# A change to a kernel

A Trainium2 kernel in raw Bass. Each change is traced through the code before it is run; then its result is given, and at the end why.

## The inputs

From the reference program:

~~~python
D_MODEL = 1024
BATCH = 1
SEQ = 1024
DEPTH = 2
N_EVEN = (DEPTH + 1) // 2
N_ODD = DEPTH // 2
HEAD_DIM = 64
EPS = 1e-6
A_WIDTH = D_MODEL // 2
A_EXPAND = 128
A_HEADS = A_WIDTH // A_EXPAND
A_HEAD_V = A_WIDTH // A_HEADS
A_CHUNK = 32
B_WIDTH = D_MODEL - A_WIDTH
B_HEADS = B_WIDTH // HEAD_DIM
DILATED_PATTERNS = ((128, 1), (512, 4), (2048, 16))
B_QBLOCK = 128
EVEN_IN = 4 * A_WIDTH + 3 * B_WIDTH
C_HEADS = D_MODEL // HEAD_DIM
C_KV_HEADS = 4
C_GROUP = C_HEADS // C_KV_HEADS
C_KV_WIDTH = C_KV_HEADS * HEAD_DIM
CMP_LEN = 32
CMP_STRIDE = 16
CMP_HIDDEN = 2 * HEAD_DIM
SLC_BLOCK = 64
SLC_TOPN = 8
SLC_QBLOCK = 32
WIN = 512
WIN_QBLOCK = 128
ODD_IN = D_MODEL + 6 * C_KV_WIDTH + 3 * C_HEADS
D_FF = -(-8 * D_MODEL // (3 * 256)) * 256
kernel_name = 'hybrid_hgrn2_dilated_nsa_trunk'
_drawn_inputs = setup_inputs
def setup_inputs(seed: int = 0) -> dict:
    key = jax.random.key(seed)
    ks = jax.random.split(key, 20)
    def nrm(k, shape, scale):
        return jax.random.normal(k, shape, jnp.float32) * scale
    def gain(k, shape):
        return 1.0 + 0.02 * jax.random.normal(k, shape, jnp.float32)
    return {
        'x': nrm(ks[0], (BATCH, SEQ, D_MODEL), 1.0),
        'attn_norm': gain(ks[1], (DEPTH, D_MODEL)),
        'ffn_norm': gain(ks[2], (DEPTH, D_MODEL)),
        'hy_w_in': nrm(ks[3], (N_EVEN, D_MODEL, EVEN_IN), D_MODEL ** -0.5),
        'hy_lb_logits': nrm(ks[4], (N_EVEN, A_WIDTH), 0.1),
        'hy_o_gain': gain(ks[5], (N_EVEN, A_WIDTH)),
        'hy_q_gain': gain(ks[6], (N_EVEN, HEAD_DIM)),
        'hy_k_gain': gain(ks[7], (N_EVEN, HEAD_DIM)),
        'hy_w_out': nrm(ks[8], (N_EVEN, D_MODEL, D_MODEL), D_MODEL ** -0.5),
        'nsa_w_in': nrm(ks[9], (N_ODD, D_MODEL, ODD_IN), D_MODEL ** -0.5),
        'nsa_q_gain': gain(ks[10], (N_ODD, HEAD_DIM)),
        'nsa_k_gain': gain(ks[11], (N_ODD, 3, HEAD_DIM)),
        'nsa_cmp_pe': nrm(ks[12], (N_ODD, 2, CMP_LEN, HEAD_DIM), 0.1),
        'nsa_cmp_w1': nrm(ks[13], (N_ODD, 2, CMP_LEN * HEAD_DIM, CMP_HIDDEN), (CMP_LEN * HEAD_DIM) ** -0.5),
        'nsa_cmp_w2': nrm(ks[14], (N_ODD, 2, CMP_HIDDEN, HEAD_DIM), CMP_HIDDEN ** -0.5),
        'nsa_w_out': nrm(ks[15], (N_ODD, D_MODEL, D_MODEL), D_MODEL ** -0.5),
        'ffn_w_gate': nrm(ks[16], (DEPTH, D_MODEL, D_FF), D_MODEL ** -0.5),
        'ffn_w_up': nrm(ks[17], (DEPTH, D_MODEL, D_FF), D_MODEL ** -0.5),
        'ffn_w_down': nrm(ks[18], (DEPTH, D_FF, D_MODEL), D_FF ** -0.5),
    }
def setup_inputs(seed=0):
    import zlib
    import numpy as np
    out = dict(_drawn_inputs(seed))
    spreads = {}
    factors = {'attn_norm': 3.107,
     'ffn_norm': 2.864,
     'hy_o_gain': 5.926,
     'hy_q_gain': 8.0,
     'hy_k_gain': 8.0,
     'nsa_q_gain': 8.0,
     'nsa_k_gain': 8.0}
    for name, (base, spread) in spreads.items():
        noise = np.random.default_rng([zlib.crc32(name.encode()), seed]).standard_normal(out[name].shape)
        drawn = base * np.exp(spread * noise) if base else spread * noise
        out[name] = __import__('jax').numpy.asarray(drawn.astype(out[name].dtype))
    for name, factor in factors.items():
        out[name] = (out[name] * factor).astype(out[name].dtype)
    return out
~~~

## The kernel

This version passes the check below. Parts that the changes do not touch are left out, as marked.

~~~python
import math
from contextlib import ExitStack
import concourse.bass as bass
import numpy as np
from concourse import mybir
F32 = mybir.dt.float32
F32R = mybir.dt.float32r
I32 = mybir.dt.int32
ALU = mybir.AluOpType
ACT = mybir.ActivationFunctionType
AX = mybir.AxisListType
P = 128
SEQ = 1024
DM = 1024
TT = SEQ // P
KD = DM // P
# ... lines 17 to 20 left out
BANK = 512
A_WIDTH = DM // 2
# ... lines 23 to 26 left out
KV_HEADS = 4
# ... lines 28 to 33 left out
SLC = 64
# ... lines 35 to 38 left out
class Stage:
    def __init__(self, nc, name):
        self.nc, self.name, self.ctx, self.sems = nc, name, ExitStack(), []
# ... lines 42 to 44 left out
    def __exit__(self, *e):
        done = self.ctx.__exit__(*e)
# ... lines 47 to 50 left out
    def sb(self, name, shape, dt=F32):
        return self.ctx.enter_context(self.nc.sbuf_tensor(f"{self.name}_{name}", shape, dt))
    def ps(self, name, shape, dt=F32):
        return self.ctx.enter_context(self.nc.psum_tensor(f"{self.name}_{name}", shape, dt))
    def sem(self, name):
        self.sems.append(self.nc.alloc_semaphore(f"{self.name}_{name}"))
        return self.sems[-1]
# ... lines 58 to 61 left out
def load_stage(nc, x, x_sb, ident):
    with Stage(nc, "load") as st:
# ... lines 64 to 66 left out
        def _(sp):
            sp.dma_start(x_sb[:], x.rearrange("o (t p) d -> p (o t) d", p=P)).then_inc(x_in, 16)
# ... lines 69 to 75 left out
def transpose_stage(nc, name, src, dst, gains, ident, norm):
    dst_hi, dst_lo = dst
    scaled = norm or gains
    with Stage(nc, name) as st:
# ... lines 80 to 92 left out
        def _(sp):
            if gains:
                sp.wait_ge(gain_set, 1)
                for g, lo, hi in gains:
                    row = g.rearrange("(o d) -> o d", o=1)
                    sp.dma_start(gain[:, lo:hi], row.to_broadcast([P, hi - lo])).then_inc(gain_in, 16)
# ... lines 99 to 103 left out
        def _(act):
# ... lines 105 to 112 left out
            for m in range(2 * TT):
                t, k0 = m // 2, (m % 2) * 4
                act.wait_ge(tr_done, m + 1)
                nc.scalar.activation(dst_hi[:, k0:k0 + 4, t * P:(t + 1) * P],
                                     tr[:, m % 4, :].rearrange("p (k c) -> p k c", c=P), ACT.Copy).then_inc(hi_done, 1)
        @block.vector
        def _(dve):
            if norm:
                dve.wait_ge(ss_done, TT)
                nc.vector.tensor_scalar(ms[:], ss[:], 1.0 / DM, EPS, ALU.mult, ALU.add).then_inc(ms_done, 1)
# ... lines 123 to 127 left out
            for t in range(TT + 1):
# ... lines 129 to 136 left out
                for half in range(2 if t else 0):
                    m = 2 * (t - 1) + half
                    k0 = half * 4
                    dve.wait_ge(hi_done, m + 1)
                    nc.vector.tensor_tensor(dst_lo[:, k0:k0 + 4, (t - 1) * P:t * P],
                                            tr[:, m % 4, :].rearrange("p (k c) -> p k c", c=P),
                                            dst_hi[:, k0:k0 + 4, (t - 1) * P:t * P].bitcast(F32), ALU.subtract).then_inc(lo_done, 1)
        @block.tensor
        def _(pe):
            for t in range(TT):
                if scaled:
                    pe.wait_ge(h_done, t + 1)
                for half in range(2):
                    m = 2 * t + half
                    if m >= 4:
                        pe.wait_ge(lo_done, m - 3)
                    for k in range(4):
                        kk = half * 4 + k
                        rows = h[:, t % 2, :] if scaled else src[:, t, :]
                        ins = nc.tensor.transpose(tr[:, m % 4, k * P:(k + 1) * P], rows[:, kk * P:(kk + 1) * P],
                                                  ident[:])
                    ins.then_inc(tr_done, 1)
def linear_stage(nc, name, lhsT, w, groups, width, dst_dram=None, add_to=None):
    kt, NG, G = sum(groups), len(groups), max(groups)
    cols = w.shape[1]
    n_chunks = cols // width
    start = [sum(groups[:g]) for g in range(NG)]
    to_dram = dst_dram is not None
    with Stage(nc, name) as st:
        raw = st.sb("raw", [P, 2, G, width])
        w_hi = st.sb("w_hi", [P, 2, G, width], F32R)
        w_lo = st.sb("w_lo", [P, 2, G, width], F32R)
        out = st.sb("out", [P, TT, width]) if to_dram else None
        acc = st.ps("acc", [P, TT, BANK])
        w_in = [st.sem(f"w_in{s}") for s in range(2)]
# ... lines 172 to 176 left out
        else:
            xc = add_to[:, :, :].rearrange("p t (c n) -> p t c n", n=width)
        block = st.block()
        def all_chunks(eng, step):
            step(0, True, n_chunks == 1)
            if n_chunks > 2:
                with eng.Fori(1, n_chunks - 1) as c:
# ... lines 184 to 186 left out
        def order(c, last):
            return [(c, g) for g in range(1, NG)] + ([] if last else [(c + 1, 0)])
        @block.sync
        def _(sp):
            def load(c, g, ahead=0):
                k0 = start[g]
                chunk = wc[:, k0:k0 + groups[g], ahead:, :][:, :, bass.ds(c, 1), :]
                sp.dma_start(raw[:, g % 2, 0:groups[g], :], chunk.rearrange("p k o n -> p k (o n)"))\
                    .then_inc(w_in[g % 2], 16)
            load(0, 0)
            load(0, 1)
            def chunk(c, first, last):
                for g in range(NG):
                    n = g + 2
                    if n >= NG and last:
# ... lines 202 to 204 left out
                    load(c, n % NG, n // NG)
            all_chunks(sp, chunk)
        @block.scalar
        def _(act):
            def split(c, g, first):
                act.wait_ge(w_in[g % 2], c * (16 * (NG // 2)) + 16 * (g // 2 + 1))
                if g >= 2:
                    act.wait_ge(used, c * (NG - 1) + g - 1)
                elif not first and g == 1:
                    act.wait_ge(acc_done, c * TT)
                elif not first:
                    act.wait_ge(used, c * (NG - 1))
                nc.scalar.activation(w_hi[:, g % 2, 0:groups[g], :], raw[:, g % 2, 0:groups[g], :], ACT.Copy)\
                    .then_inc(hi_done, 1)
            def chunk(c, first, last):
                for cc, g in order(c, last):
                    split(cc, g, first and g > 0)
                if to_dram:
                    if not first:
                        act.wait_ge(y_out, c * 16)
                    for t in range(TT):
                        act.wait_ge(acc_done, c * TT + t + 1)
                        nc.scalar.activation(out[:, t, :], acc[:, t, 0:width], ACT.Copy).then_inc(acc_free, 1)
            split(0, 0, True)
            all_chunks(act, chunk)
        @block.vector
        def _(dve):
            def split(c, g):
                dve.wait_ge(hi_done, c * NG + g + 1)
                nc.vector.tensor_tensor(w_lo[:, g % 2, 0:groups[g], :], raw[:, g % 2, 0:groups[g], :],
                                        w_hi[:, g % 2, 0:groups[g], :].bitcast(F32), ALU.subtract).then_inc(lo_done, 1)
            def chunk(c, first, last):
                for cc, g in order(c, last):
                    split(cc, g)
                if not to_dram:
                    for t in range(TT):
                        dve.wait_ge(acc_done, c * TT + t + 1)
                        xs = xc[:, t, bass.ds(c, 1), :].rearrange("p o n -> p (o n)")
                        nc.vector.tensor_tensor(xs, acc[:, t, 0:width], xs, ALU.add).then_inc(acc_free, 1)
            split(0, 0)
            all_chunks(dve, chunk)
        @block.tensor
        def _(pe):
            def chunk(c, first, last):
                for g in range(NG):
                    pe.wait_ge(lo_done, c * NG + g + 1)
                    for k in range(start[g], start[g] + groups[g]):
                        for t in range(TT):
                            if k == 0 and not first:
                                pe.wait_ge(acc_free, c * TT + t + 1 - TT)
                            x_hi, x_lo = (x[:, k, t * P:(t + 1) * P] for x in lhsT)
                            r_hi, r_lo = (x[:, g % 2, k - start[g], :] for x in (w_hi, w_lo))
                            nc.tensor.matmul(acc[:, t, 0:width], x_hi, r_hi, start=k == 0, stop=False)
                            nc.tensor.matmul(acc[:, t, 0:width], x_hi, r_lo, start=False, stop=False)
                            ins = nc.tensor.matmul(acc[:, t, 0:width], x_lo, r_hi, start=False, stop=k == kt - 1)
                            if k == kt - 1:
                                ins.then_inc(acc_done, 1)
                    if g < NG - 1:
                        ins.then_inc(used, 1)
            all_chunks(pe, chunk)
        @block.gpsimd
        def _(pool):
            def store(c, first, last):
                pool.wait_ge(acc_free, (c + 1) * TT)
                pool.dma_start(dc[:, :, bass.ds(c, 1), :].rearrange("p t o n -> p t (o n)"), out[:]).then_inc(y_out, 16)
# ... lines 270 to 312 stand in the diff
                            for half in range(2):
                                end = k == KD - 1 and w is w_lo
                                ins = nc.tensor.matmul(acc[:, m, half, :], w[:, m, k, :],
                                                       h[:, k, half * HALF:(half + 1) * HALF],
# ... lines 317 to 374 stand in the diff
    NL = len(LEVELS)
    BLK = SEQ // D8
    CB = P // D8
    width = [D8 - s for s in range(D8)]
    off = [BLK * sum(width[:s]) for s in range(D8 + 1)]
    TINY = 2.0 ** -64
    with Stage(nc, "hg") as st:
        qf = st.sb("qf", [P, 2, 2, TT, P])
        v = st.sb("v", [P, 2, TT, V])
        lb0 = st.sb("lb0", [P, HEADS])
        lbs = st.sb("lbs", [P, 6, HEADS])
        f = st.sb("f", [P, SEQ])
        q = st.sb("q", [P, SEQ])
        k = st.sb("k", [P, SEQ])
        b = st.sb("b", [P, SEQ])
        reset = st.sb("reset", [P, SEQ])
        qb2 = st.sb("qb", [P, 2, SEQ])
        decay2 = st.sb("decay", [P, 2, TT])
        kl2 = st.sb("kl", [P, 2, SEQ])
        lev2 = st.sb("lev", [P, 2, NL, SEQ])
        near2 = st.sb("near", [P, 2, off[D8]])
        pick = st.sb("pick", [P, D8, P])
        m_lev = st.sb("m_lev", [P, NL, P])
        m_near = st.sb("m_near", [P, P])
        sm = st.sb("sm", [P, 2, NL + 1, P])
        kt = st.sb("kt", [P, 2, P])
        state = st.sb("state", [P, 2, V])
        ps_tr = st.ps("ps_tr", [P, 2, BANK])
        ps_l = st.ps("ps_l", [P, 2, BANK])
        ps_n = st.ps("ps_n", [P, 1, BANK])
        ps_kb = st.ps("ps_k", [P, 1, BANK])
        ps_ub = st.ps("ps_u", [P, 1, BANK])
        ps_o = st.ps("ps_o", [P, 1, BANK])
# ... lines 408 to 429 left out
        def _(sp):
            with nc.allow_non_contiguous_dma(reason="a bound per partition"):
                sp.dma_start(lb0[:], lb_logits.rearrange("o (h k) -> k (o h)", k=P)).then_inc(lb_in, 16)
            def load_qf(it, x):
                for n, src in enumerate((f_cols, q_cols)):
                    sp.dma_start(qf[:, x, n, :, :], src[:, :, bass.ds(it, 1), x, :].rearrange("p t o v -> p t (o v)")).then_inc(qf_in[x], 16)
            def load_v(it, x):
                sp.dma_start(v[:, x, :, :], v_cols[:, :, bass.ds(it, 1), x, :].rearrange("p t o v -> p t (o v)")).then_inc(v_in[x], 16)
# ... lines 438 to 440 left out
            with sp.Fori(1, HEADS // 2) as it:
# ... lines 442 to 447 left out
        def _(pool):
# ... lines 449 to 456 left out
            for n, h in enumerate(LEVELS):
# ... lines 458 to 461 left out
            for n, h in enumerate(LEVELS):
# ... lines 463 to 469 left out
            for n, h in enumerate(LEVELS):
# ... lines 471 to 475 left out
        def heads(eng, prepare, chunk, tail):
            for part in range(TT):
                prepare(0, 0, part)
            def body(it, last):
                for x in range(2):
                    for c in range(TT):
# ... lines 482 to 484 left out
                        elif not last:
                            prepare(it + 1, 0, c)
                    tail(it, x)
            with eng.Fori(0, HEADS // 2 - 1) as it:
# ... lines 489 to 545 left out
        def _(act):
# ... lines 547 to 574 left out
            def take(it, x, c):
                dst = mixed[:, :, 0:A_WIDTH].rearrange("p t (i x v) -> p t i x v", x=2, v=V)
                act.wait_ge(o_done, (it * 2 + x) * TT + c + 1)
                nc.scalar.activation(dst[:, c, bass.ds(it, 1), x, :].rearrange("p o v -> p (o v)"),
                                     ps_o[:, 0, 0:V], ACT.Copy).then_inc(o_taken, 1)
            def chunk(it, x, c):
# ... lines 581 to 584 left out
                nc.scalar.activation(kt[:, c % 2, :], ps_k, ACT.Copy).then_inc(kt_done, 1)
# ... lines 586 to 589 left out
        def _(dve):
            dve.wait_ge(lb_in, 16)
            nc.vector.tensor_tensor(lbs[:, 0, :], lb0[:], lb0[:], ALU.subtract).then_inc(lb_step, 1)
# ... lines 593 to 597 left out
            nc.vector.tensor_tensor(lbs[:, 4, :], lbs[:, 3, :], lbs[:, 3, :], ALU.subtract).then_inc(lb_step, 1)
            dve.wait_ge(lb_step, 4)
            nc.vector.tensor_scalar(lbs[:, 5, :], lbs[:, 4, :], -1.0, 1.0, ALU.mult, ALU.add).then_inc(lb_step, 1)
            dve.wait_ge(lb_step, 5)
            dve.wait_ge(setup, 7 + 2 * NL)
            def prepare(it, x, part):
# ... lines 604 to 615 left out
                if part == 0:
                    dve.wait_ge(sig_done, head * 2 + 1)
                    nc.vector.tensor_scalar(f[:], f[:], one_lb, lb, ALU.mult, ALU.add).then_inc(f_done, 1)
                    dve.wait_ge(f_done, head * 2 + 1)
                    nc.vector.tensor_scalar(k[:], f[:], -1.0, 1.0, ALU.mult, ALU.add).then_inc(k_done, 1)
# ... lines 621 to 625 left out
                elif part == 2:
                    dve.wait_ge(lf_done, head + 1)
                    nc.vector.tensor_tensor_scan(b[:], reset[:], f[:], 0.0, ALU.mult, ALU.add).then_inc(b_done, 1)
                    dve.wait_ge(b_done, head + 1)
                    b3 = b[:].rearrange("p (c t) -> p c t", t=P)
                    nc.vector.tensor_tensor(kl.rearrange("p (c t) -> p c t", t=P), b3[:, :, P - 1:P].to_broadcast([P, TT, P]), b3,
                                            ALU.subtract).then_inc(diff_done, 1)
                    for n, h in enumerate(LEVELS):
# ... lines 634 to 637 left out
                        nc.vector.tensor_tensor(to_right, right, middle, ALU.subtract).then_inc(diff_done, 1)
# ... lines 639 to 671 left out
            def chunk(it, x, c):
# ... lines 673 to 681 left out
                else:
                    dve.wait_ge(state_done, head * (TT - 1) + c)
                    nc.vector.scalar_tensor_tensor(state[:, (c + 1) % 2, :], state[:, c % 2, :], decay2[:, x, c:c + 1], ps_u,
                                                   ALU.mult, ALU.add).then_inc(state_done, 1)
            heads(dve, prepare, chunk, lambda it, x: None)
    hgrn_out_stage(nc, proj, mixed)
def hgrn_out_stage(nc, proj, mixed):
    HEADS, V = A_HEADS, A_WIDTH // A_HEADS
    with Stage(nc, "hgo") as st:
        g = st.sb("g", [P, TT, A_WIDTH])
        sg = st.sb("sg", [P, TT, A_WIDTH])
# ... lines 693 to 704 left out
        def _(act):
            nc.scalar.activation(sq[:], o, ACT.Square).then_inc(sq_done, 1)
            act.wait_ge(g_in, 16)
            nc.scalar.activation(sg[:], g[:], ACT.Sigmoid).then_inc(sg_done, 1)
# ... lines 709 to 711 left out
        def _(dve):
# ... lines 713 to 716 left out
            nc.vector.tensor_scalar(ms[:], ss[:], 1.0 / V, EPS, ALU.mult, ALU.add).then_inc(norm, 1)
            dve.wait_ge(sg_done, 1)
            nc.vector.tensor_tensor(sg[:], sg[:], g[:], ALU.mult).then_inc(silu_done, 1)
# ... lines 720 to 728 left out
def heads_stage(nc, name, src, quads, ident):
    Q = 4
    whole = [n for n, q in enumerate(quads) if q[1] is not None]
    in_parts = [n for n, q in enumerate(quads) if q[2] is not None]
    with Stage(nc, name) as st:
        raw = st.sb("raw", [P, 2, TT, Q, HD])
# ... lines 735 to 770 left out
        def _(pool):
# ... lines 772 to 792 left out
            def store(n):
                dst, parts = quads[n][1:3]
# ... lines 795 to 807 left out
            for s in range(2):
                if any(n % 2 == s for n in whole):
                    pool.wait_ge(outT_out[s], 16 * sum(n % 2 == s for n in whole))
            if in_parts:
                pool.wait_ge(parts_out, 32 * len(in_parts))
        def take(eng, who, n):
            if n - 2 in whole:
                eng.wait_ge(outT_out[n % 2], 16 * sum(x % 2 == n % 2 for x in whole if x < n))
# ... lines 816 to 819 left out
            for t in range(who, TT, 2):
                eng.wait_ge(tr_done, n * TT + t + 1)
                to, of = outT[:, n % 2, :, t * P:(t + 1) * P], tr[:, t, :].rearrange("r (h c) -> r h c", c=P)
                if who == 0:
                    nc.scalar.activation(to, of, ACT.Copy, scale=gsc[:, n:n + 1]).then_inc(taken[0], 1)
# ... lines 825 to 827 left out
        def _(act):
            for n in range(len(quads) + 1):
                if n < len(quads) and n in normed:
# ... lines 831 to 834 left out
                    nc.scalar.activation(sq[:], raw[:, n % 2, :, :, :], ACT.Square).then_inc(sq_done, 1)
# ... lines 836 to 839 left out
                if n - 1 in in_parts:
# ... lines 841 to 845 left out
                    nc.scalar.activation(out_hi[:], outT[:, (n - 1) % 2, :, :], ACT.Copy).then_inc(hi_done, 1)
        @block.vector
        def _(dve):
# ... lines 849 to 852 left out
            for n in range(len(quads) + 1):
                if n < len(quads):
                    s = n % 2
                    dve.wait_ge(raw_in[s], 16 * (n // 2 + 1))
                    if n in normed:
# ... lines 858 to 862 left out
                        nc.vector.tensor_scalar(ms[:], ss[:], 1.0 / HD, EPS, ALU.mult, ALU.add).then_inc(ms_done, 1)
# ... lines 864 to 873 left out
                    else:
                        nc.vector.tensor_copy(tok[:, s, :, :, 0:HD].rearrange("p t h d -> p (t h) d"),
                                              raw[:, s, :, :, :].rearrange("p t h d -> p (t h) d")).then_inc(tok_done, 1)
# ... lines 877 to 893 left out
def bias_parts_stage(nc, name, bias, rows, cols, ident):
    with Stage(nc, name) as st:
# ... lines 896 to 898 left out
        hi, lo = cols
        @block.tensor
        def _(pe):
            for d in range(TT):
                at = SEQ - (d + 1) * P
                nc.tensor.transpose(tr[:, d // 4, (d % 4) * P:(d % 4 + 1) * P], bias[:, at:at + P], ident[:]).then_inc(tr_done, 1)
        @block.scalar
        def _(act):
            nc.scalar.activation(rows[:], bias[:], ACT.Copy)
            act.wait_ge(tr_done, TT)
            nc.scalar.activation(hi[:], tr[:, :, :].rearrange("p a b -> p (a b)"), ACT.Copy).then_inc(hi_done, 1)
# ... lines 910 to 915 left out
    def __init__(self, kT, v, group, rows, cols, at, span, gate0=0, selected=False):
        self.kT, self.v, self.group, self.rows, self.cols, self.at = kT, v, group, rows, [c for c in cols if c is not None], at
# ... lines 918 to 927 left out
def attention_stage(nc, name, n_heads, qT, branches, mixed, col0, ident, gates=None, selT=None):
    NB = len(branches)
    S = 4
# ... lines 931 to 938 left out
    U = len(units)
    chunks, of_unit = [], []
    for u, (_, _, br, strip) in enumerate(units):
# ... lines 942 to 947 left out
    for u, (_, _, br, strip) in enumerate(units):
# ... lines 949 to 958 left out
    R = 6
# ... lines 960 to 962 left out
    with Stage(nc, name) as st:
# ... lines 964 to 1014 left out
        def ahead(it, c, last):
            return [(it, c)] if c < C else [] if last else [(it + 1, c - C)]
        def ended(it, c, first):
# ... lines 1018 to 1029 left out
        def _(sp):
# ... lines 1031 to 1039 left out
            def load_k(it, s):
                hi, lo = kv_of(it, s)[0]
# ... lines 1042 to 1055 left out
            with sp.Fori(1, ROUNDS) as it:
                for done, load, s in reload:
                    sp.wait_ge(pv_done, it * C + done - C)
# ... lines 1059 to 1077 left out
        def _(pe):
            pe.wait_ge(setup, 7)
            def maxima(it, m):
# ... lines 1081 to 1088 left out
                parts = [(qa[:, hh, i * P:(i + 1) * P], kc[:, s, j * P:(j + w) * P], 0, w)]
                for pos, n in branches[br].runs([i - j - x for x in range(w)]):
                    at = SEQ - (i - j - pos + 1) * P
# ... lines 1092 to 1096 left out
            def scores(it, c):
# ... lines 1098 to 1106 left out
                parts = [(kb[:, s, key], qb[:, hh, tok], 0, w), (ka[:, s, key], qa[:, hh, tok], 0, w),
                         (minus_one[:], shift[:, u % 2, t0 * P:(t0 + w) * P], 0, w)]
                for pos, n in branches[br].runs([i - j for i in range(i0, i1 + 1)]):
                    at = (i0 + pos - j) * P
# ... lines 1111 to 1142 left out
            def body(it, first, last):
                for c in range(C):
                    todo = events(maxima_at, it, c, last)
                    half = (len(todo) + 1) // 2
# ... lines 1147 to 1159 left out
        def _(act):
            nc.scalar.activation(ident_r[:], ident[:], ACT.Copy).then_inc(setup, 1)
            act.wait_ge(block_row, 3)
            for s in range(SETS):
                for to in (ka, kc):
                    zero = 1.0 if branches[0 if per_head else s].selected else 0.0
                    nc.scalar.activation(to[HD:P, s, :], base[HD:P, :], ACT.Copy, scale=zero).then_inc(setup, 1)
            def exps(it, c):
                w = (chunks[c][3] - chunks[c][2] + 1) * P
                act.wait_ge(s_done, it * C + c + 1)
                if not cold(it, c, R):
                    act.wait_ge(lo_done, it * C + c - R + 1)
                nc.scalar.activation(pr[:, c % R, 0:w], ps_s[:, c % RB, 0:w], ACT.Exp).then_inc(p_done, 1)
            def high(it, c):
                w = (chunks[c][3] - chunks[c][2] + 1) * P
                act.wait_ge(p_done, it * C + c + 1)
                if not cold(it, c, R):
                    act.wait_ge(pv_done, it * C + c - R + 1)
                nc.scalar.activation(p_hi[:, c % R, 0:w], pr[:, c % R, 0:w], ACT.Copy).then_inc(hi_done, 1)
            def evacuate(it, u):
# ... lines 1180 to 1182 left out
                nc.scalar.activation(oT[:, u % 2, :], ps_o[:, u % 2, :], ACT.Copy).then_inc(oT_done, 1)
            def split(it, s):
                act.wait_ge(v_in[s], it * 16 + 16)
                nc.scalar.activation(v_hi[:, s, :, 0:HD], v_raw[:, s, :, :], ACT.Copy).then_inc(v_hi_done, 1)
# ... lines 1187 to 1204 left out
        def _(dve):
# ... lines 1206 to 1210 left out
            def maximum(it, m):
                u, x, _, w, half = pieces[m]
# ... lines 1213 to 1219 left out
            def low(it, c):
                w = (chunks[c][3] - chunks[c][2] + 1) * P
                dve.wait_ge(hi_done, it * C + c + 1)
                nc.vector.tensor_tensor(p_lo[:, c % R, 0:w], pr[:, c % R, 0:w], p_hi[:, c % R, 0:w].bitcast(F32),
                                        ALU.subtract).then_inc(lo_done, 1)
            def output(it, u):
                _, hh, br, strip = units[u]
                done = (it * U + u) * links
                tiles = mixed[:, strip * S:(strip + 1) * S, col0:col0 + n_heads * HD]
# ... lines 1229 to 1233 left out
                dve.wait_ge(step, done + 1)
# ... lines 1235 to 1241 left out
                dve.wait_ge(step, done + 2)
# ... lines 1243 to 1246 left out
            def split(it, s):
                dve.wait_ge(v_hi_done, it * SETS + s + 1)
                nc.vector.tensor_tensor(v_lo[:, s, :, 0:HD], v_raw[:, s, :, :], v_hi[:, s, :, 0:HD].bitcast(F32),
                                        ALU.subtract).then_inc(v_lo_done, 1)
# ... lines 1251 to 1268 left out
def compress_stage(nc, kvT, pe, w1, w2, k_gain, gate_cols, kcT, vc, gates, ident):
    G = KV_HEADS
    NW = N_CMP
    with Stage(nc, "cmp") as st:
# ... lines 1273 to 1299 left out
        def _(sp):
            sp.dma_start(pes[:], pe.rearrange("v l d -> (v l) d")).then_inc(pe_in, 16)
            for v in range(2):
                sp.dma_start(w1s[:, v, :, :], w1[v, :, :].rearrange("(l d) h -> d l h", d=HD)).then_inc(in_sem, 16)
                sp.dma_start(w2s[:, v, :], w2[v, :, :]).then_inc(in_sem, 16)
                sp.dma_start(t_in[:, v, :, :], kvT[v * G:(v + 1) * G, 0:HD, :].rearrange("g r t -> r g t")).then_inc(in_sem, 16)
# ... lines 1306 to 1348 left out
        def _(act):
            act.wait_ge(bias_ready, 2)
            nc.scalar.activation(pb[:], ps_b[:, :, 0:1].rearrange("p v o -> p (v o)"), ACT.Copy).then_inc(pb_done, 1)
            act.wait_ge(pb_done, 1)
            for v in range(2):
                act.wait_ge(hid_ready, v + 1)
                nc.scalar.activation(hid[:, v, :], ps_h[:, v, 0:G * NW], ACT.Silu, bias=pb[:, v:v + 1]).then_inc(hid_done, 1)
# ... lines 1356 to 1363 left out
        def _(dve):
# ... lines 1365 to 1367 left out
            nc.vector.tensor_reduce(ss[:], sq[:], AX.X, ALU.add).then_inc(norm, 1)
            dve.wait_ge(norm, 1)
            nc.vector.tensor_scalar(ms[:], ss[:], 1.0 / HD, EPS, ALU.mult, ALU.add).then_inc(norm, 1)
# ... lines 1371 to 1382 left out
def select_stage(nc, qT, kcT, vc, gates, sel, mixed, ident):
# ... lines 1384 to 1389 left out
    with Stage(nc, "sel") as st:
# ... lines 1391 to 1420 left out
        def _(sp):
            def load(it, x):
                for j in range(J):
                    sp.dma_start(q[:, x, j, :], qv[bass.ds(it, 1), x, :, j, :].rearrange("o r t -> (o r) t")).then_inc(in_sem[x], 16)
# ... lines 1425 to 1503 left out
        def _(dve):
            nc.vector.memset(force[:], 0.0).then_inc(force_set, 1)
            dve.wait_ge(force_set, 1)
            for i in range(FIRST, TT):
                for half in range(2):
                    cur = 2 * i + half
                    rows = slice(half * SLC, (half + 1) * SLC)
# ... lines 1511 to 1517 left out
            with dve.Fori(0, ROUNDS) as it:
                def negate(n):
                    i = n % TT
                    dve.wait_ge(s_done, it * N + n + 1)
                    nc.vector.tensor_tensor(s[:, n % 2, :, :], ps_s[:, n % 2, 0:J * CMP_PAD].rearrange("p (j c) -> p j c", c=CMP_PAD),
                                            cmask[:, i:i + 1, :].to_broadcast([P, J, CMP_PAD]), ALU.add).then_inc(masked, 1)
# ... lines 1524 to 1537 left out
                def pick(n):
                    i = n % TT
                    m = picks.index(n)
                    at = it * (7 * len(picks)) + 7 * m
                    dve.wait_ge(pn_done, it * N + n + 1)
                    nc.vector.tensor_reduce(both[:, 1:], pn[:, n % 2, :, :].rearrange("p j n -> p n j"), AX.X, ALU.add).then_inc(sel_link, 1)
                    dve.wait_ge(sel_link, at + 1)
                    nc.vector.tensor_reduce(quad[:], both[:, 1:].rearrange("p (m w) -> p m w", w=SLC // CMP_STRIDE), AX.X, ALU.add)\
                        .then_inc(sel_link, 1)
                    dve.wait_ge(sel_link, at + 2)
                    nc.vector.tensor_tensor(imp[:], quad[:], both[:, 0:CMP_PAD:SLC // CMP_STRIDE], ALU.add).then_inc(sel_link, 1)
                    dve.wait_ge(sel_link, at + 3)
                    nc.vector.tensor_tensor(score[:], imp[:], force[:, i, :], ALU.add).then_inc(sel_link, 1)
                    dve.wait_ge(sel_link, at + 4)
                    nc.vector.nop(nofuse=True)
                    nc.vector.max(top[:], score[:]).then_inc(sel_link, 1)
                    dve.wait_ge(sel_link, at + 5)
                    nc.vector.nop(nofuse=True)
                    nc.vector.match_replace(marked[:], top[:], score[:], PICKED).then_inc(sel_link, 1)
                    dve.wait_ge(sel_link, at + 6)
                    nc.vector.tensor_scalar(sel[:, :, i, :].rearrange("p (i s) n -> p i s n", s=2)[:, bass.ds(it, 1), n // TT, :]
                                            .rearrange("p o n -> p (o n)"), marked[:], PICKED, NEG, ALU.not_equal, ALU.mult)\
                        .then_inc(sel_link, 1)
                def output(n):
                    x, i = divmod(n, TT)
                    dve.wait_ge(o_done, it * N + n + 1)
                    dst = mixed[:, i, :].rearrange("p (i s j d) -> p i s j d", s=2, j=J, d=HD)[:, bass.ds(it, 1), x, :, :]
                    g = gates[:, i, 0:C_HEADS].rearrange("p (i s j) -> p i s j", s=2, j=J)[:, bass.ds(it, 1), x, :]
# ... lines 1566 to 1579 left out
def dilated_bias_stage(nc, bias):
    reach = ((128, 1), (512, 4), (2048, 16))
    with Stage(nc, "dil") as st:
# ... lines 1583 to 1597 left out
        def _(dve):
# ... lines 1599 to 1602 left out
            for n, (window, dilation) in enumerate(reach[1:]):
                at = 2 + 4 * n
                nc.vector.tensor_scalar(r[:], d[:], dilation - 1, None, ALU.bitwise_and).then_inc(step, 1)
                dve.wait_ge(step, at + 1)
                nc.vector.tensor_scalar(a[:], r[:], 0.0, None, ALU.is_equal).then_inc(step, 1)
                dve.wait_ge(step, at + 2)
                nc.vector.scalar_tensor_tensor(b[:], df[:], float(window), a[:], ALU.is_le, ALU.mult).then_inc(step, 1)
                dve.wait_ge(step, at + 3)
                nc.vector.tensor_tensor(c[:], c[:], b[:], ALU.add).then_inc(step, 1)
                dve.wait_ge(step, at + 4)
            nc.vector.tensor_scalar(a[:], c[:], 0.0, NEG, ALU.is_equal, ALU.mult).then_inc(step, 1)
            for n, count in enumerate((2, 3)):
                at = 11 + 2 * n
                nc.vector.tensor_scalar(b[:], c[:], float(count), math.log(count), ALU.is_equal, ALU.mult).then_inc(step, 1)
                dve.wait_ge(step, at + 1)
                nc.vector.tensor_tensor(a[:], a[:], b[:], ALU.add).then_inc(step, 1)
                dve.wait_ge(step, at + 2)
# ... lines 1620 to 1632 left out
def transposed_selection_stage(nc, sel, selT, ident):
    with Stage(nc, "selT") as st:
        blocks = st.sb("blocks", [N_SLC, KV_HEADS, SEQ], F32R)
        tr = st.ps("tr", [N_SLC, KV_HEADS, 2 * BANK])
# ... lines 1637 to 1645 left out
        def _(act):
            for g in range(KV_HEADS):
                act.wait_ge(tr_done, g + 1)
                nc.scalar.activation(blocks[:, g, :], tr[:, g, :], ACT.Copy).then_inc(taken, 1)
# ... lines 1650 to 1654 left out
def store_stage(nc, x_sb, out):
    with Stage(nc, "store") as st:
# ... lines 1657 to 1659 left out
        def _(sp):
            sp.dma_start(out.rearrange("o (t p) d -> p (o t) d", p=P), x_sb[:]).then_inc(x_out, 16)
            sp.wait_ge(x_out, 16)
def trunk(nc, x, attn_norm, ffn_norm, hy_w_in, hy_lb_logits, hy_o_gain, hy_q_gain, hy_k_gain, hy_w_out, nsa_w_in,
          nsa_q_gain, nsa_k_gain, nsa_cmp_pe, nsa_cmp_w1, nsa_cmp_w2, nsa_w_out, ffn_w_gate, ffn_w_up, ffn_w_down, out):
    def slopes(n, first, count):
        return [2.0 ** (-8.0 * (h + 1) / n) for h in range(first, first + count)]
    def dram(name, shape):
        return nc.dram_tensor(name, shape, F32).ap()
    def dram_parts(name, shape):
        return [dram(f"{name}_{part}", shape) for part in ("hi", "lo")]
    def some(parts, first, count=4):
        return [part[first:first + count, :, :] for part in parts]
    proj0 = dram("proj0", (SEQ, EVEN_IN))
    q0T, k0T = dram_parts("q0T", (B_HEADS, HA, SEQ)), dram_parts("k0T", (B_HEADS, HA, SEQ))
    proj1 = dram("proj1", (SEQ, ODD_IN))
    q1T = dram("q1T", (C_HEADS, HA, SEQ))
    q1T_parts = dram_parts("q1T", (C_HEADS, HA, SEQ))
    kvT = dram("kvT", (2 * KV_HEADS, HA, SEQ))
    k1T = dram_parts("k1T", (2 * KV_HEADS, HA, SEQ))
    selT = dram("selT", (KV_HEADS, N_SLC, SEQ))
    Q = 4 * HD
    with ExitStack() as whole:
        def sb(ctx, name, shape, dt=F32):
            return ctx.enter_context(nc.sbuf_tensor(name, shape, dt))
        def parts(ctx, name, shape):
            return [ctx.enter_context(nc.sbuf_tensor(f"{name}_{part}", shape, F32R)) for part in ("hi", "lo")]
        x_sb = sb(whole, "x_sb", [P, TT, DM])
        ident = sb(whole, "ident", [P, P])
        load_stage(nc, x, x_sb, ident)
        def ffn(layer):
# ... lines 1691 to 1702 stand in the diff
            linear_stage(nc, "in0", hT, hy_w_in[0, :, :], (4, 4), BANK, dst_dram=proj0)
        with ExitStack() as c:
            mixed = sb(c, "mixed0", [P, TT, DM])
            hgrn_stage(nc, proj0, hy_lb_logits, mixed, ident)
            with ExitStack() as c2:
                rows, cols = sb(c2, "dil_rows", [P, SEQ], F32R), parts(c2, "dil_cols", [P, SEQ])
                with ExitStack() as c3:
                    bias = sb(c3, "dil_bias", [P, SEQ])
                    dilated_bias_stage(nc, bias)
                    bias_parts_stage(nc, "dil_parts", bias, rows, cols, ident)
                at = 4 * A_WIDTH
                quads = [(at + Q * n, None, some(q0T, 4 * n), hy_q_gain[0, :], HD ** -0.5, slopes(B_HEADS, 4 * n, 4))
                         for n in range(2)]
                at += B_HEADS * HD
                quads += [(at + Q * n, None, some(k0T, 4 * n), hy_k_gain[0, :], 1.0, None) for n in range(2)]
                heads_stage(nc, "heads0", proj0, quads, ident)
                at += B_HEADS * HD
                dilated = Branch(k0T, proj0[:, at:at + B_HEADS * HD], 1, rows, cols, range(TT), TT)
                attention_stage(nc, "at0", B_HEADS, q0T, [dilated], mixed, A_WIDTH, ident)
            mT = parts(c, "mT0", [P, KD, SEQ])
            transpose_stage(nc, "mt0", mixed, mT, [(hy_o_gain[0, :], 0, A_WIDTH)], ident, False)
            linear_stage(nc, "out0", mT, hy_w_out[0, :, :], (4, 4), BANK, add_to=x_sb)
        ffn(0)
        with ExitStack() as c:
            hT = parts(c, "hT1", [P, KD, SEQ])
            transpose_stage(nc, "an1", x_sb, hT, [(attn_norm[1, :], 0, DM)], ident, True)
            linear_stage(nc, "in1", hT, nsa_w_in[0, :, :], (4, 4), ODD_IN // 8, dst_dram=proj1)
        main = DM + 6 * KV_W
        with ExitStack() as c:
            mixed = sb(c, "mixed1", [P, TT, DM])
            with ExitStack() as c2:
                gates = sb(c2, "gates", [P, TT, 3 * C_HEADS])
                kcT = sb(c2, "kcT", [HA, KV_HEADS, CMP_PAD])
                vc = sb(c2, "vc", [CMP_PAD, KV_HEADS, HD])
                sel = sb(c2, "sel", [P, KV_HEADS, TT, N_SLC])
                masks = []
                for mask in ("causal", "window"):
                    masks.append((sb(c2, f"{mask}_rows", [P, SEQ], F32R), [sb(c2, f"{mask}_cols", [P, SEQ], F32R), None]))
                with ExitStack() as c3:
# ... lines 1742 to 1747 left out
                quads += [(DM, kvT[0:4, :, :], None, None, 1.0, None), (DM + KV_W, kvT[4:8, :, :], None, None, 1.0, None),
                          (DM + 2 * KV_W, None, some(k1T, 0), nsa_k_gain[0, 1, :], 1.0, None),
                          (DM + 4 * KV_W, None, some(k1T, 4), nsa_k_gain[0, 2, :], 1.0, None)]
# ... lines 1751 to 1754 left out
                vs, vw = DM + 3 * KV_W, DM + 5 * KV_W
# ... lines 1756 to 1759 left out
            mT = parts(c, "mT1", [P, KD, SEQ])
            transpose_stage(nc, "mt1", mixed, mT, [], ident, False)
            linear_stage(nc, "out1", mT, nsa_w_out[0, :, :], (4, 4), BANK, add_to=x_sb)
        ffn(1)
        store_stage(nc, x_sb, out)
_INS = ["x", "attn_norm", "ffn_norm", "hy_w_in", "hy_lb_logits", "hy_o_gain", "hy_q_gain", "hy_k_gain", "hy_w_out",
        "nsa_w_in", "nsa_q_gain", "nsa_k_gain", "nsa_cmp_pe", "nsa_cmp_w1", "nsa_cmp_w2", "nsa_w_out",
        "ffn_w_gate", "ffn_w_up", "ffn_w_down"]
def kernel(**inputs):
# ... lines 1769 to 1772 left out
    for name in _INS:
        a = np.ascontiguousarray(inputs[name])
        arrays[f"in_{name}"] = a
        args.append(nc.dram_tensor(f"in_{name}", a.shape, mybir.dt.from_np(a.dtype), kind="ExternalInput").ap())
    args.append(nc.dram_tensor("out_x", (1, SEQ, DM), F32, kind="ExternalOutput").ap())
    trunk(nc, *args)
    return _run(nc, [arrays], core_ids=[0]).results[0]["out_x"]
~~~

## The check

Each version is built for the chip and then run in the instruction-level simulator with its race detector on. The run must end, and the outputs must be finite and agree with the reference within bounds. A version can fail by a data race, a semaphore race, a deadlock, NaN or inf, wrong values, a read of memory that it has not written, or a refusal by the build. The simulator fills memory that was never written with NaN and refuses most reads of bytes that still belong to an earlier tile.

## Change 1, to the kernel above

~~~diff
--- before.py
+++ after.py
@@ -270,43 +270,81 @@
             if to_dram:
                 all_chunks(pool, store)
                 pool.wait_ge(y_out, 16 * n_chunks)
-def ffn_stage(nc, name, hT, w_gate, w_up, actT):
+def ffn_stage(nc, name, hT, w_gate, w_up, w_down, x_sb):
     NF = w_gate.shape[1] // P
+    GROUPS = (6, 6, 5, 5)
+    GMAX = max(GROUPS)
+    F0 = [sum(GROUPS[:g]) for g in range(len(GROUPS))]
     HALF = SEQ // 2
+    S = TT // 2
+    R = 4
+    PASSES = [(c, half) for c in range(DM // BANK) for half in range(2)]
+    tiles, of_group = [], []
+    for g, G in enumerate(GROUPS):
+        of_group.append(range(len(tiles), len(tiles) + len(PASSES) * G))
+        tiles += [(g, p, k) for p in range(len(PASSES)) for k in range(G)]
     with Stage(nc, name) as st:
         raw = st.sb("raw", [P, 2, KD, P])
         w_hi = st.sb("w_hi", [P, 2, KD, P], F32R)
         w_lo = st.sb("w_lo", [P, 2, KD, P], F32R)
         sg = st.sb("sg", [P, 2, HALF])
+        a_hi = st.sb("a_hi", [P, GMAX, SEQ], F32R)
+        a_lo = st.sb("a_lo", [P, GMAX, SEQ], F32R)
+        d_raw = st.sb("d_raw", [P, R, BANK])
+        d_hi = st.sb("d_hi", [P, R, BANK], F32R)
+        d_lo = st.sb("d_lo", [P, R, BANK], F32R)
         acc = st.ps("acc", [P, 2, 2, BANK])
+        acc_d = st.ps("acc_d", [P, S, BANK])
         w_in = [st.sem("gate_in"), st.sem("up_in")]
         split_hi = [st.sem("gate_hi"), st.sem("up_hi")]
         split_lo = [st.sem("gate_lo"), st.sem("up_lo")]
         acc_done = [st.sem("gate_done"), st.sem("up_done")]
         silu_done, prod_done, act_hi, act_lo = (st.sem(n) for n in ("silu_done", "prod_done", "act_hi", "act_lo"))
+        d_in = [st.sem(f"d_in{r}") for r in range(R)]
+        d_hi_done, d_lo_done, d_used, down_done, added = (
+            st.sem(n) for n in ("d_hi_done", "d_lo_done", "d_used", "down_done", "added"))
         views = [w.rearrange("(k p) (c n) -> p k c n", p=P, n=P) for w in (w_gate, w_up)]
-        a_hi, a_lo = actT
+        d_view = w_down.rearrange("(k p) (c n) -> p k c n", p=P, n=BANK)
         block = st.block()
-        def at(a, f, half):
-            return a[:, bass.ds(f, 1), half * HALF:(half + 1) * HALF].rearrange("p o n -> p (o n)")
+        def last_of(f):
+            for g, G in enumerate(GROUPS):
+                if f == F0[g] + G - 1:
+                    return g
+            return None
         @block.sync
         def _(sp):
-            def load(f, m, ahead=0):
-                sp.dma_start(raw[:, m, :, :], views[m][:, :, ahead:, :][:, :, bass.ds(f, 1), :]
-                             .rearrange("p k o n -> p k (o n)")).then_inc(w_in[m], 16)
+            def load(f, m):
+                if f:
+                    sp.wait_ge(split_hi[m], f)
+                    sp.wait_ge(split_lo[m], f)
+                sp.dma_start(raw[:, m, :, :], views[m][:, :, f, :]).then_inc(w_in[m], 16)
+            def load_down(n):
+                g, p, k = tiles[n]
+                if n >= R:
+                    sp.wait_ge(d_hi_done, n - R + 1)
+                    sp.wait_ge(d_lo_done, n - R + 1)
+                sp.dma_start(d_raw[:, n % R, :], d_view[:, F0[g] + k, PASSES[p][0], :]).then_inc(d_in[n % R], 16)
             for m in range(2):
                 load(0, m)
-            with sp.Fori(0, NF - 1) as f:
-                for m in range(2):
-                    sp.wait_ge(split_hi[m], f + 1)
-                    sp.wait_ge(split_lo[m], f + 1)
-                    load(f, m, 1)
+            for n in of_group[0][:R]:
+                load_down(n)
+            for f in range(NF):
+                if f + 1 < NF:
+                    for m in range(2):
+                        load(f + 1, m)
+                g = last_of(f)
+                if g is not None:
+                    for n in of_group[g][R:]:
+                        load_down(n)
+                    if g + 1 < len(GROUPS):
+                        for n in of_group[g + 1][:R]:
+                            load_down(n)
         @block.tensor
         def _(pe):
-            def tile(f, first):
+            def up(f):
                 for m in range(2):
                     pe.wait_ge(split_lo[m], f + 1)
-                    if not first:
+                    if f:
                         pe.wait_ge((silu_done, prod_done)[m], f * 2)
                     for k in range(KD):
                         for w, h in ((w_hi, hT[0]), (w_hi, hT[1]), (w_lo, hT[0])):
@@ -317,58 +355,111 @@
                                                        start=k == 0 and w is w_hi and h is hT[0], stop=end)
                                 if end:
                                     ins.then_inc(acc_done[m], 1)
-            tile(0, True)
-            with pe.Fori(1, NF) as f:
-                tile(f, False)
+            def down(g):
+                G = GROUPS[g]
+                for n in of_group[g]:
+                    _, p, k = tiles[n]
+                    half = PASSES[p][1]
+                    done = (g * len(PASSES) + p) * S
+                    pe.wait_ge(d_lo_done, n + 1)
+                    if p < 2:
+                        pe.wait_ge(act_lo, 2 * (F0[g] + k) + half + 1)
+                    for x in range(S):
+                        t = half * S + x
+                        if k == 0 and done:
+                            pe.wait_ge(added, done + x + 1 - S)
+                        rows = slice(t * P, (t + 1) * P)
+                        nc.tensor.matmul(acc_d[:, x, :], a_hi[:, k, rows], d_hi[:, n % R, :], start=k == 0, stop=False)
+                        nc.tensor.matmul(acc_d[:, x, :], a_hi[:, k, rows], d_lo[:, n % R, :], start=False, stop=False)
+                        ins = nc.tensor.matmul(acc_d[:, x, :], a_lo[:, k, rows], d_hi[:, n % R, :], start=False, stop=k == G - 1)
+                        if k == G - 1:
+                            ins.then_inc(down_done, 1)
+                    if k == G - 1:
+                        ins = nc.tensor.nop(nofuse=True)
+                    ins.then_inc(d_used, 1)
+            for f in range(NF):
+                up(f)
+                g = last_of(f)
+                if g is not None:
+                    down(g)
         @block.scalar
         def _(act):
-            def split(f, m, first=False):
+            def split(f, m):
                 act.wait_ge(w_in[m], f * 16 + 16)
-                if not first:
+                if f:
                     act.wait_ge(acc_done[m], f * 2)
                 nc.scalar.activation(w_hi[:, m, :, :], raw[:, m, :, :], ACT.Copy).then_inc(split_hi[m], 1)
-            def tile(f, first, last):
-                if not last:
+            def high_down(n):
+                act.wait_ge(d_in[n % R], 16 * (n // R + 1))
+                if n >= R:
+                    act.wait_ge(d_used, n - R + 1)
+                nc.scalar.activation(d_hi[:, n % R, :], d_raw[:, n % R, :], ACT.Copy).then_inc(d_hi_done, 1)
+            split(0, 0)
+            split(0, 1)
+            for f in range(NF):
+                g = last_of(f)
+                if g is not None:
+                    for n in of_group[g][:R]:
+                        high_down(n)
+                if f + 1 < NF:
                     split(f + 1, 0)
                 for half in range(2):
                     act.wait_ge(acc_done[0], f * 2 + half + 1)
-                    if not first:
+                    if f:
                         act.wait_ge(act_lo, f * 2 + half - 1)
                     nc.scalar.activation(sg[:, half, :], acc[:, 0, half, :], ACT.Silu).then_inc(silu_done, 1)
-                if not last:
+                if f + 1 < NF:
                     split(f + 1, 1)
+                slot = f - max(x for x in F0 if x <= f)
                 for half in range(2):
                     act.wait_ge(prod_done, f * 2 + half + 1)
-                    nc.scalar.activation(at(a_hi, f, half), sg[:, half, :], ACT.Copy).then_inc(act_hi, 1)
-            split(0, 0, True)
-            split(0, 1, True)
-            tile(0, True, False)
-            with act.Fori(1, NF - 1) as f:
-                tile(f, False, False)
-            tile(NF - 1, False, True)
+                    nc.scalar.activation(a_hi[:, slot, half * HALF:(half + 1) * HALF], sg[:, half, :], ACT.Copy).then_inc(act_hi, 1)
+                if g is not None:
+                    for n in of_group[g][R:]:
+                        high_down(n)
         @block.vector
         def _(dve):
             def split(f, m):
                 dve.wait_ge(split_hi[m], f + 1)
                 nc.vector.tensor_tensor(w_lo[:, m, :, :], raw[:, m, :, :], w_hi[:, m, :, :].bitcast(F32),
                                         ALU.subtract).then_inc(split_lo[m], 1)
-            def tile(f, last):
-                if not last:
-                    split(f + 1, 0)
-                    split(f + 1, 1)
+            def low_down(n):
+                dve.wait_ge(d_hi_done, n + 1)
+                nc.vector.tensor_tensor(d_lo[:, n % R, :], d_raw[:, n % R, :], d_hi[:, n % R, :].bitcast(F32),
+                                        ALU.subtract).then_inc(d_lo_done, 1)
+            def add(g, p):
+                c, half = PASSES[p]
+                for x in range(S):
+                    dve.wait_ge(down_done, (g * len(PASSES) + p) * S + x + 1)
+                    rows = x_sb[:, half * S + x, c * BANK:(c + 1) * BANK]
+                    nc.vector.tensor_tensor(rows, acc_d[:, x, :], rows, ALU.add).then_inc(added, 1)
+            for m in range(2):
+                split(0, m)
+            for f in range(NF):
+                g = last_of(f)
+                if g is not None:
+                    for n in of_group[g][:R]:
+                        low_down(n)
+                if f + 1 < NF:
+                    for m in range(2):
+                        split(f + 1, m)
                 for half in range(2):
                     dve.wait_ge(acc_done[1], f * 2 + half + 1)
                     dve.wait_ge(silu_done, f * 2 + half + 1)
                     nc.vector.tensor_tensor(sg[:, half, :], acc[:, 1, half, :], sg[:, half, :], ALU.mult).then_inc(prod_done, 1)
+                slot = f - max(x for x in F0 if x <= f)
                 for half in range(2):
                     dve.wait_ge(act_hi, f * 2 + half + 1)
-                    nc.vector.tensor_tensor(at(a_lo, f, half), sg[:, half, :], at(a_hi, f, half).bitcast(F32),
+                    nc.vector.tensor_tensor(a_lo[:, slot, half * HALF:(half + 1) * HALF], sg[:, half, :],
+                                            a_hi[:, slot, half * HALF:(half + 1) * HALF].bitcast(F32),
                                             ALU.subtract).then_inc(act_lo, 1)
-            split(0, 0)
-            split(0, 1)
-            with dve.Fori(0, NF - 1) as f:
-                tile(f, False)
-            tile(NF - 1, True)
+                if g is not None:
+                    for n in of_group[g][R:]:
+                        low_down(n)
+                        _, p, k = tiles[n]
+                        if p and k == 1:
+                            add(g, p - 1)
+                    add(g, len(PASSES) - 1)
 def hgrn_stage(nc, proj, lb_logits, mixed, ident):
     HEADS, V, D8 = A_HEADS, A_WIDTH // A_HEADS, 8
     LEVELS = (64, 32, 16, 8)
@@ -1691,12 +1782,7 @@
             with ExitStack() as c:
                 hT = parts(c, f"ffn_hT{layer}", [P, KD, SEQ])
                 transpose_stage(nc, f"fn{layer}", x_sb, hT, [(ffn_norm[layer, :], 0, DM)], ident, True)
-                for n, (f0, groups) in enumerate(((0, (2, 2, 2, 2)), (8, (2, 2, 2, 2)), (16, (3, 3)))):
-                    lo, hi = f0 * P, (f0 + sum(groups)) * P
-                    with ExitStack() as c2:
-                        actT = parts(c2, f"actT{layer}_{n}", [P, sum(groups), SEQ])
-                        ffn_stage(nc, f"up{layer}_{n}", hT, ffn_w_gate[layer, :, lo:hi], ffn_w_up[layer, :, lo:hi], actT)
-                        linear_stage(nc, f"down{layer}_{n}", actT, ffn_w_down[layer, lo:hi, :], groups, BANK, add_to=x_sb)
+                ffn_stage(nc, f"ffn{layer}", hT, ffn_w_gate[layer, :, :], ffn_w_up[layer, :, :], ffn_w_down[layer, :, :], x_sb)
         with ExitStack() as c:
             hT = parts(c, "hT0", [P, KD, SEQ])
             transpose_stage(nc, "an0", x_sb, hT, [(attn_norm[0, :], 0, DM)], ident, True)
~~~

### Trace

1. Hunks in order.
 - Signature: `ffn_stage` takes `w_down, x_sb` in place of `actT`.
 - Tables: `GROUPS`, `F0`, `PASSES`, `tiles`, `of_group`.
 - Buffers: `a_hi/a_lo` [P,6,1024], `d_raw/d_hi/d_lo` [P,4,512], PSUM `acc_d` of 4 banks. Semaphores: `d_in[4]`, `d_hi_done`, `d_lo_done`, `d_used`, `down_done`, `added`.
 - SP: loops unrolled, `load_down` added.
 - PE: `down(g)` added, with a `nc.tensor.nop` carrying `d_used`.
 - ACT: `high_down`, slot-indexed `a_hi`.
 - DVE: `low_down`, `add`, slot-indexed `a_lo`.
 - Trunk: one `ffn_stage` per layer replaces three up/down pairs.

2. Shapes. D_FF = 11·256 = 2816, so NF = 22 = 6+6+5+5 and F0 = 0, 6, 12, 17. PASSES = (0,0), (0,1), (1,0), (1,1). Groups hold tiles 0–23, 24–47, 48–67 and 68–87. `d_view[:, F0[g]+k, c, :]` reaches k index 21 of 22 and c 1 of 2. All in range.

3. Space, per partition. x_sb 32 KiB, ident 0.5, hT pair 64, raw/w_hi/w_lo 24, sg 4, a pair 48, d triple 24: 196.5 KiB. The SBUF page of the Trainium skill gives about 208 KiB usable, so the margin exceeds 11 KiB. PSUM: `acc` 2·2 banks plus `acc_d` 4 banks is exactly 8. Both fit.

4. Operands. The PE reads SBUF F32R tiles and writes fp32 PSUM, 512 columns per bank. The DVE add takes one PSUM input and one SBUF input. Slots are written by ACT and DVE for k = 0..G−1 before PE reads them, guarded by `act_lo`. For k=5, pass 0, group 0 the wait is 2·5+0+1 = 11, and for pass 1 it is 12. `act_lo` rises twice per f, half 0 first, so 11 means f=5 half 0 is written. `a_lo` waited on `act_hi`, so `a_hi` is covered as well. Passes 2 and 3 reuse halves already waited for.

5. Can the up half stall at f=5? SP issues load(6,0) and load(6,1), needing splits of f=5, done earlier. ACT runs high_down(0..3), whose tiles were loaded at the start; split(6,0) at `acc_done[0]`≥12; two silus; split(6,1) at `acc_done[1]`≥12; then `a_hi`. DVE runs low_down(0..3), split(6,0), split(6,1), products, `a_lo`. PE's up(5) needs `silu_done`≥10 and `prod_done`≥10, both from f=4. There is no cycle.

6. Down ring, group 0. PE tile 0 needs `d_lo_done`≥1 and `act_lo`≥1. ACT high_down(4) needs `d_used`≥1 and `d_in[0]`≥32; SP loads tile 4 after `d_hi_done`≥1 and `d_lo_done`≥1. At tile 6 (k=0, pass 1) done=4, so PE waits `added`≥1..4. DVE reaches add(0,0) after low_down(7), which needs high_down(7), which needs `d_used`≥4, already given by tile 3. It proceeds. With G=5 the add comes at index 6 and high_down at that offset needs only the third tile of the previous pass; same outcome. SP's loads of 24..27 need at most `d_hi_done`≥24, reached in f=5, so load(7) is not trapped behind them.

7. Last trip. At f=21 tiles 68–87 run and add(3,3) waits `down_done` up to 64, which equals 4·4·4. `added` also ends at 64. No deadlock is visible.

8. Is `x_sb` read after write on DVE ordered between groups? add(1,0) waits `down_done`≥17. That matmul's bank was opened after PE waited `added`≥13; the wait also follows group 0's pass 0 add by far. Passes repeat the same rows only four passes later, so the chain through `added` covers them. Each acc_d bank is likewise reopened only after its own add, so PE writes do not meet DVE reads.

9. Slot reuse of `a_hi`. At f=6 ACT writes slot 0 after `prod_done`≥13, which follows `acc_done[1]`≥13 from up(6), issued after down(0). The tensor page says matmuls start and complete in program order, so down(0) has finished reading. `sg` reuse keeps its `act_lo` wait.

10. Ring-slot reuse of `d_hi` and `d_lo`: who says PE has finished with a slot? For k<G−1, `ins` is the last matmul of the tile and raises `d_used` on its completion. For k=G−1 that matmul already has `down_done`, and the code does `ins = nc.tensor.nop(nofuse=True)` followed by `ins.then_inc(d_used, 1)`. The PSUM page treats this very form: a nop is a sequencer instruction, the sequencer waits only until earlier instructions are dispatched, so its increment may fire while a matmul is in flight, and it is not a completion signal.

11. Follow it with numbers. Tile 5 is k=5 of pass 0, slot 1: twelve matmuls read `d_hi[:,1]` and `d_lo[:,1]`, then the nop gives the sixth `d_used`. ACT's high_down(9) waits `d_in[1]`≥48 and `d_used`≥6, then writes `d_hi[:,1]`. Does another wait order it after tile 5's matmuls? The load of tile 9 needs `d_hi_done`≥6 and `d_lo_done`≥6, which are splits, not reads by PE. ACT's previous wait is `d_used`≥5, which vouches at most for tile 4. `down_done` would vouch for tile 5, but only DVE waits on it, and DVE's add(0,0) comes after low_down(7); ACT's high_down(9) does not depend on that add through its own waits. DVE's low_down(9) does follow add(0,0) in its queue, so `d_lo` is protected, while `d_hi` is not.

12. Could the early nop also miscount? If it fires before tile 4's matmul completes, `d_used`≥5 can be met by the nop instead of by tile 4, freeing slot 0 for high_down(8) early. The same uncertainty therefore reaches a neighbouring tile, with a semaphore-race flavour. It recurs at the end of the first three passes of each group.

13. Weighing. Shapes, space, the deadlock question, PSUM banks and `x_sb` all close. The open fault is the nop increment: an ACT write of `d_hi[:,1]` against PE reads of tile 5, with nothing that vouches for completion. In time the DMA refill may hide it, so values would probably stay right; a detector that follows ordering would report a data race first. If the simulator lets a PE nop retire behind the matmuls, the version would pass, and that doubt is considerable. The forecast is a data race.

Verdict before the run: it fails with a data race (chance of passing: 42 in 100).

### Result

The version failed with a semaphore race.

~~~text
SemaphoreRace: PE (I-7914) increments semaphore 118:ffn0_d_used from 5 to 6 and is not ordered after Activation (I-10810)'s wait for it >= 3, which can be met by PE (I-7871) (incremented it to 3) and also by this update: on hardware the wait may pass after either.
~~~

## Trying a fix

Steps 10 to 12 found it. PE's I-7914 is tile 5's nop, taking `ffn0_d_used` from 5 to 6. Activation's I-10810 waits for 3 in `high_down(6)`, met by tile 2's I-7871. Each tile needs a matmul's completion as its signal; `down_done` already supplies it for closing tiles.

~~~diff
--- before.py
+++ after.py
@@ -375,7 +375,6 @@
                         if k == G - 1:
                             ins.then_inc(down_done, 1)
-                    if k == G - 1:
-                        ins = nc.tensor.nop(nofuse=True)
-                    ins.then_inc(d_used, 1)
+                    if k < G - 1:
+                        ins.then_inc(d_used, 1)
             for f in range(NF):
                 up(f)
@@ -393,5 +392,10 @@
                 act.wait_ge(d_in[n % R], 16 * (n // R + 1))
                 if n >= R:
-                    act.wait_ge(d_used, n - R + 1)
+                    g, p, k = tiles[n - R]
+                    q = g * len(PASSES) + p
+                    if k == GROUPS[g] - 1:
+                        act.wait_ge(down_done, (q + 1) * S)
+                    else:
+                        act.wait_ge(d_used, n - R + 1 - q)
                 nc.scalar.activation(d_hi[:, n % R, :], d_raw[:, n % R, :], ACT.Copy).then_inc(d_hi_done, 1)
             split(0, 0)
~~~

Every `d_used` and `down_done` step now comes from a matmul, so later increments follow the counted ones. `high_down(9)` waits for `down_done` 4, `high_down(10)` for `d_used` 6: tiles 0 to 4 and 6. PE closes pass 0 without tile 9, and DVE's add after tile 7 opens pass 1, so no cycle appears. `d_lo` is covered through `d_hi_done`. A wrong count or a fault hidden elsewhere in the long change remains the risk, judged small. Chance of passing: 88 in 100.

The patched version passed the check.

The run confirms that matmul completions alone can release the weight slots: no race, deadlock or wrong value remained in the simulator; the patched version was not run on a chip. The patch cures the fault. It gives up only the single per-tile counter, none of the change and no overlap: each wait still asks for just the tile whose slot is reused. The printed code shows no other nop that raises a semaphore.

## Why change 1 failed

The PSUM page of the Trainium skill decides the case: a nop runs on the sequencer, which waits only for dispatch, so its increment may fire with matmuls in flight. Before the change, `linear_stage` raised `used` only for `g < NG - 1` and waited for `acc_done` at the last group. By that page the early increment is real on a chip, and wrong weights could be used; not run there.

The trace in hindsight. Steps 10 and 11 found the nop, and step 12 the substitution, but step 12 named only `d_used` ≥ 5 and called it a "semaphore-race flavour". Step 13 then ranked the data race first without comparing when each wait is met.

The printed code decides it. Of PE's waits before tile 5's nop, the one that reaches furthest into ACT's ring waits is `pe.wait_ge(d_lo_done, n + 1)`, that is 6, which vouches only for `high_down(5)` and its `d_used` ≥ 2; the `act_lo` ≥ 11 after it is met by DVE, which for it needs only ACT work queued before `high_down(4)`. So the waits for 3, 4 and 5 are all open to the nop, and `high_down(6)` with 3 comes first, before the overwrite by `high_down(9)` that step 11 followed.

Step 11's exposure of `d_hi[:, 1, :]` is sound by the skill page, though no run shows it. The patched version lacks it, since `high_down(9)` waits for `down_done` ≥ 4. Step 3's 196.5 KiB and step 7's final 64 hold.

To carry over. When a PE nop increments a semaphore that matmuls also increment, list every wait on that semaphore for a count below the nop's own that is not yet known to have passed when the nop dispatches, and whose counted matmuls are not known to have completed, neither to PE by then nor to the waiting engine when it reaches the wait; each can be met by the nop in place of an earlier matmul, so a semaphore race may precede the buffer overwrite.
